# A change to a kernel

A Trainium2 kernel in Tile. Each change is traced through the code before it is run; then its result is given, and at the end why.

## The inputs

From the reference program:

~~~python
D_MODEL = 1024
BATCH = 1
SEQ = 4096
DEPTH = 1
N_MIXERS = 4
EPS = 1e-6
NEG = -1e30
BIG = 1e30
T5_BUCKETS = 32
T5_MAX_DIST = 128
ATTN_HEADS = 16
HEAD_DIM = D_MODEL // ATTN_HEADS
KV_HEADS = 4
GQA = ATTN_HEADS // KV_HEADS
Q_BLOCK = 128
SWA_WINDOW = 128
RWKV_HEAD = 64
RWKV_HEADS = D_MODEL // RWKV_HEAD
RWKV_LORA_W = 64
RWKV_LORA_A = 64
RWKV_GN_EPS = 64e-5
NSA_CMP_LEN = 32
NSA_CMP_STRIDE = 16
NSA_CMP_HIDDEN = 128
NSA_SEL_LEN = 64
NSA_TOPK = 16
NSA_WINDOW = 512
NSA_SEL_QCHUNK = 64
LRU_WIDTH = 1280
LRU_BLOCKS = 16
LRU_BLOCK = LRU_WIDTH // LRU_BLOCKS
LRU_C = 8.0
CONV_WIDTH = 4
kernel_name = "hybrid_swa_rwkv7_nsa_rglru_trunk"
~~~

The reference program's inputs, by name, type and shape:

~~~text
x: float32 [1, 4096, 1024]
t5_table: float32 [32, 16]
norm_g: float32 [1, 1024]
final_g: float32 [1024]
a_w_in: float32 [1, 1024, 2560]
a_sinks: float32 [1, 16]
a_w_out: float32 [1, 1024, 1024]
b_mu: float32 [0, 6, 1024]
b_w_in: float32 [0, 1024, 4096]
b_w0: float32 [0, 1024]
b_w1: float32 [0, 1024, 64]
b_w2: float32 [0, 64, 1024]
b_a0: float32 [0, 1024]
b_a1: float32 [0, 1024, 64]
b_a2: float32 [0, 64, 1024]
b_k_k: float32 [0, 1024]
b_k_a: float32 [0, 1024]
b_r_k: float32 [0, 16, 64]
b_lnx_w: float32 [0, 1024]
b_lnx_b: float32 [0, 1024]
b_w_out: float32 [0, 1024, 1024]
c_w_in: float32 [0, 1024, 3632]
c_cmp_pos_k: float32 [0, 32, 64]
c_cmp_k_w1: float32 [0, 2048, 128]
c_cmp_k_w2: float32 [0, 128, 64]
c_cmp_pos_v: float32 [0, 32, 64]
c_cmp_v_w1: float32 [0, 2048, 128]
c_cmp_v_w2: float32 [0, 128, 64]
c_w_out: float32 [0, 1024, 1024]
d_w_in: float32 [0, 1024, 2560]
d_conv_w: float32 [0, 4, 1280]
d_conv_b: float32 [0, 1280]
d_gate_a_w: float32 [0, 16, 80, 80]
d_gate_a_b: float32 [0, 1280]
d_gate_x_w: float32 [0, 16, 80, 80]
d_gate_x_b: float32 [0, 1280]
d_lambda: float32 [0, 1280]
d_w_out: float32 [0, 1280, 1024]
~~~

## The kernel

This version passes the check below. Parts that the changes do not touch are left out, as marked.

~~~python
import math
from contextlib import ExitStack
import numpy as np
import concourse.bass as bass
import concourse.tile as tile
from concourse import mybir
from concourse._compat import with_exitstack
F32 = mybir.dt.float32
F16 = mybir.dt.float16
I32 = mybir.dt.int32
AF = mybir.ActivationFunctionType
OP = mybir.AluOpType
AX = mybir.AxisListType
T = 4096
D = 1024
H = 16
G = 4
HD = 64
P = 128
KC = D // P
TB = 256
NTB = T // TB
WIN = 128
BUCKETS = 32
MAX_DIST = 128
EPS = 1e-6
BIG = 1e34
SX = 2.0 ** 6
SW = 2.0 ** 6
SQ = 2.0 ** 4
SP = 2.0 ** 10
SY = 2.0 ** 2
SO = 2.0 ** 8
PROJ = SX * SW
SCORE = SQ * SQ * math.sqrt(HD)
YS = SY / (SQ * SP * 2.0 * PROJ)
# ... lines 37 to 48 left out
def tile_swa_block(ctx, tc, x, xt, t5, norm_g, final_g, w_q, w_kv, w_z, sinks, w_out, hot, out):
    nc = tc.nc
    NQ, NKV = H * HD, G * HD
    const = ctx.enter_context(tc.tile_pool(name="const", bufs=1))
    work = ctx.enter_context(tc.tile_pool(name="work", bufs=1))
    start = ExitStack()
    ramp = start.enter_context(tc.tile_pool(name="ramp", bufs=1))
    pools = {}
    def open_attn():
        start.close()
        pools["attn"] = ctx.enter_context(tc.tile_pool(name="attn", bufs=1, reuse_waits="tile"))
    def atile(shape, dt, tag, bufs):
# ... lines 61 to 67 stand in the diff
    nc.vector.memset(mhalf, -0.5)
# ... lines 69 to 84 stand in the diff
    RIGHT = ("11", "t1", "t2", "21", "t3", "22", "t4")
# ... lines 86 to 91 stand in the diff
    wqs = {n: dram.tile([P, 4, 2, 512], F16, name=f"wqs{n}") for n in range(NRES, 7)}
    wzs = {n: dram.tile([P, 4, 2, 512], F16, name=f"wzs{n}") for n in set(LEFT) | set(BLOCKS)}
    wos = {n: dram.tile([P, 4, 2, 512], F16, name=f"wos{n}") for n in set(RIGHT) | set(BLOCKS)}
    def split(hi, lo, f, scale):
        nc.scalar.activation(hi, f, AF.Copy, scale=scale)
        nc.vector.scalar_tensor_tensor(lo, f, scale, hi, op0=OP.mult, op1=OP.subtract)
    def load_kv(kc):
        st = work.tile([P, 512], F32, tag=("q00", "q01", "q10", "q11", "z00", "z01", "z10", "z11")[kc], name="wst",
                       bufs=1)
        nc.sync.dma_start(st, w_kv[kc * P:(kc + 1) * P, :])
        return st
    def load_pair(w, c, st):
# ... lines 104 to 106 left out
    def factor(name, left, st):
        def blk(i, j):
            return st[:, j - 1, (i - 1) * 512:i * 512] if left else st[:, i - 1, (j - 1) * 512:j * 512]
        if name[0] not in "st":
            return blk(int(name[0]), int(name[1]))
        dst, l, r, op = {"s1": ((2, 1), (2, 1), (2, 2), OP.add), "s2": ((2, 1), (2, 1), (1, 1), OP.subtract),
                         "s3": ((1, 1), (2, 2), (2, 1), OP.subtract), "s4": ((1, 2), (1, 2), (2, 1), OP.subtract),
                         "t1": ((1, 2), (1, 2), (1, 1), OP.subtract), "t2": ((1, 2), (2, 2), (1, 2), OP.subtract),
                         "t3": ((1, 1), (1, 2), (1, 1), OP.subtract), "t4": ((2, 1), (2, 1), (1, 2), OP.subtract)}[name]
        nc.gpsimd.tensor_tensor(blk(*dst), blk(*l), blk(*r), op=op)
        return blk(*dst)
    def g_of(name, left, c):
        return gs[:, 4 * int(name[1]) - 4 + c:4 * int(name[1]) - 3 + c] if left else SO
# ... lines 120 to 126 left out
    def plain_z(name, raw):
        w = work.tile([P, 4, 2, 512], F16, tag="ws", name="ws", bufs=3)
        for c in range(4):
            split(w[:, c, 0], w[:, c, 1], factor(name, True, raw[c]), g_of(name, True, c))
        WS["z", name] = w
        nc.scalar.dma_start(wzs[name], w)
    def plain_o(c):
# ... lines 134 to 136 left out
    def sums(w, c, left, to):
        st = work.tile([P, 2, D], F32, tag="xin", name="wst", bufs=1)
        load_pair(w, c, st)
        if left:
            for j in range(2):
                nc.scalar.activation(st[:, j, :], st[:, j, :], AF.Copy, scale=gs[:, 4 * j + c:4 * j + c + 1])
        for n, name in enumerate(LEFT if left else RIGHT):
            if name[0] in "st":
                to(n, name, c, factor(name, left, st))
    def sum_q(n, name, c, f):
        split(wq[n][:, c, 0], wq[n][:, c, 1], f, 1.0)
    def sum_z(n, name, c, f):
        to_dram(wzs[name], c, f, 1.0)
    def sum_o(n, name, c, f):
        to_dram(wos[name], c, f, SO)
    ji = const.tile([P, P], I32, name="ji")
    nc.gpsimd.iota(ji, pattern=[[1, P]], base=0, channel_multiplier=-1)
    ident = const.tile([P, P], F32, name="ident")
    nc.vector.tensor_scalar(ident, ji, 0.0, None, op0=OP.is_equal)
    own_m = const.tile([P, P], F16, name="own_m")
    nc.vector.tensor_scalar(own_m, ji, 0.0, None, op0=OP.is_ge)
    ij = const.tile([P, HD], I32, name="ij")
    for a in range(2):
        nc.gpsimd.iota(ij[a * HD:(a + 1) * HD], pattern=[[-1, HD]], base=0, channel_multiplier=1)
    sel = const.tile([P, HD], I32, name="sel")
    nc.vector.tensor_scalar(sel, ij, 0.0, None, op0=OP.is_ge)
    pre = const.tile([P, 2, P], F32, name="pre")
    nc.vector.memset(pre[:, 0, HD:], -BIG)
    nc.vector.memset(pre[:, 1, :HD], 0.0)
    for r in range(2):
# ... lines 167 to 182 stand in the diff
        for t in range(2):
            nc.tensor.transpose(p[:, t * P:(t + 1) * P], xs[tb, t].to_broadcast([P, P]), ident)
        rows[tb] = p
    def x_scale(tb, i):
        f = xf[tb, i]
        nc.vector.tensor_tensor(f, f, rows[tb][:, None, :].to_broadcast([P, 4, TB]), op=OP.mult)
    XB, XS = {}, {}
    def x_split(tb, i):
        d = work.tile([P, 4, 2, TB], F16, tag=f"xb{i}", name="xb", bufs=1)
# ... lines 192 to 203 stand in the diff
        XS[tb, n] = d
    PASSES = ((0, 0), (0, 1), (1, 0))
    def right_x(tb, name, kc, xi):
        if name[0] == "t":
            return XS[tb, name][:, kc, xi, :]
        i, t = int(name[0]) - 1, int(name[1]) - 1
        return XB[tb, i][:, kc, xi, t * P:(t + 1) * P]
    WS = {}
    def load_s(key, name, src):
        WS[key, name] = work.tile([P, 4, 2, 512], F16, tag="ws", name="ws", bufs=3)
        nc.sync.dma_start(WS[key, name], src)
    def stream(key, name):
        return lambda kc, wi: WS[key, name][:, kc, wi, :]
    def left_q(name):
        n = LEFT.index(name)
        return (lambda kc, wi: wq[n][:, kc, wi, :]) if n < NRES else stream("q", name)
    def left_q_plain(name):
        return lambda kc, wi: wq[HOME[name]][:, kc, wi, :]
    def left_z(name):
        return stream("z", name)
    def product_t(tb, left, right, p, place, fresh):
        for c in range(4):
            k = 0
            for kc in range(4):
                for wi, xi in PASSES:
                    nc.tensor.matmul(place(p, c), left(kc, wi)[:, c * P:(c + 1) * P], right_x(tb, right, kc, xi),
# ... lines 230 to 232 left out
    def place_q(p, c):
        return p.rearrange("p (b s c i) -> p b c s i", b=2, s=2, c=2)[:, c // 2, c % 2]
    def place_z(p, c):
# ... lines 236 to 238 left out
    def proj_k(tb, gp, p):
        k = 0
        for kc in range(KC):
            for wi, xi in PASSES:
                nc.tensor.matmul(p[:, gp * TB:(gp + 1) * TB], wkv[:, kc, wi, gp * P:(gp + 1) * P], xx(tb, xi, kc),
                                 start=k == 0, stop=k == 23)
                k += 1
    Q, V, Z = {}, {}, {}
    K = const.tile([P, 2, 2, 2, P + TB], F16, name="K")
    nc.vector.memset(K[:, :, :, :, TB:], 0.0)
    def copy_m(p, scale):
        m = work.tile([P, 512], F32, tag="mc", name="mc", bufs=4)
        nc.scalar.activation(m, p, AF.Copy, scale=scale)
        return m
    def add_m(p, m):
        c = work.tile([P, 512], F32, tag="cc", name="cc", bufs=2)
        nc.vector.tensor_tensor(c, p, m, op=OP.add)
        return c
    def add_mm(a, b):
        c = work.tile([P, 512], F32, tag="cc", name="cc", bufs=2)
        nc.gpsimd.tensor_tensor(c, a, b, op=OP.add)
        return c
    def done_q(tb, gp, t, f):
        q = work.tile([P, 2, 512], F16, tag=f"q{gp}{t}", name="q", bufs=1)
        for e in range(2):
            own, other = slice(e * HD, (e + 1) * HD), slice((1 - e) * HD, (2 - e) * HD)
# ... lines 265 to 280 stand in the diff
            for wi, xi in PASSES:
                nc.tensor.matmul(p[:, t * TB:(t + 1) * TB], xx(tb, xi, kc)[:, t * P:(t + 1) * P],
# ... lines 283 to 288 stand in the diff
        pv = p.rearrange("p (t f) -> p t f", t=2)
        f = work.tile([P, 2, NKV], F32, tag="vf", name="vf", bufs=2)
        VF[tb] = f
# ... lines 292 to 303 stand in the diff
        nc.vector.tensor_tensor(dv[:, :, 1, :], d, dv[:, :, 0, :], op=OP.subtract)
    def done_z(tb, gp, t, f):
        z = work.tile([P, 512], F32, tag=f"z{gp}{t}", name="z", bufs=1)
        nc.scalar.activation(z, f, AF.Tanh, scale=0.5 / PROJ)
        nc.vector.scalar_tensor_tensor(z, z, 1.0, f, op0=OP.add, op1=OP.mult)
        Z[tb, gp, t] = z
    bias = const.tile([P, H // 2, HD + P], F32, name="bias")
    sink = const.tile([P, G, 2, 2], F32, name="sink")
    gf = const.tile([P, D], F32, name="gf")
    def make_bias():
        th = const.tile([BUCKETS, H], F32, name="th")
        nc.sync.dma_start(th, t5)
        hb = work.tile([BUCKETS, 2 * WIN], F32, tag="mc", name="hb", bufs=4)
        nc.sync.dma_start(hb, hot)
        s1 = const.tile([P, H], F32, name="s1")
        nc.sync.dma_start(s1, bass.AP(tensor=sinks.tensor, offset=sinks.offset, ap=[[0, P], [1, H]]))
        pe = ps("tp", 2)
        nc.tensor.matmul(pe[:H, :2 * WIN], th, hb, start=True, stop=True)
        row = work.tile([H, 2 * WIN], F32, tag="cc", name="row", bufs=2)
        nc.vector.tensor_scalar(row, pe[:H, :2 * WIN], SCORE, None, op0=OP.mult)
        scr = dram.tile([H, HD, 2 * WIN], F32, name="scr")
        nc.sync.dma_start(scr, row[:, None, :].to_broadcast([H, HD, 2 * WIN]))
        for e in range(2):
            src = bass.AP(tensor=scr.tensor, offset=scr.offset + e * HD * 2 * WIN + HD - 1,
                          ap=[[2 * WIN - 1, HD], [2 * HD * 2 * WIN, H // 2], [1, HD + P]])
            nc.sync.dma_start(bias[e * HD:(e + 1) * HD], src)
        nc.sync.dma_start(gf, bass.AP(tensor=final_g.tensor, offset=final_g.offset, ap=[[0, P], [1, D]]))
# ... lines 331 to 344 stand in the diff
                lhs = q[:, e, (2 * hp + r) * P:(2 * hp + r + 1) * P]
                for hl in range(2):
                    k = K[:, e, hl, self.gp]
                    if r == 0:
                        rhs = k[:, self.t * P:self.t * P + 3 * HD]
                    else:
                        a = k[:, self.t * P + 3 * HD:self.t * P + 4 * HD]
# ... lines 352 to 403 stand in the diff
            self.pt[e] = w
            self.pm[e] = atile([P, 2, 512], F16, f"pm{e}", 1)
            nc.vector.tensor_tensor(self.pm[e].rearrange("p l (h q) -> p (l h) q", h=4),
# ... lines 407 to 413 stand in the diff
            else:
                todo = [(self.pt, V[tb] if t else V[tb - 1], 1 - t), (self.pm, DV[tb], t)]
            n = 3 * len(todo)
            k = 0
            for w, v, vt in todo:
                for vi, pi in PASSES:
                    for e in range(2):
                        g = 2 * self.gp + e
                        nc.tensor.matmul(o[e * HD:(e + 1) * HD, :], v[:, vt, vi, g * HD:(g + 1) * HD], w[e][:, pi],
                                         start=k == 0, stop=k == n - 1)
                    k += 1
            self.o = o
        def gate(self):
            y = atile([P, 512], F32, f"y{self.gp}{self.t}", 1)
            nc.vector.scalar_tensor_tensor(y, self.o, YS, Z[self.tb, self.gp, self.t], op0=OP.mult, op1=OP.mult)
            Y[self.tb, self.t, self.gp] = y
    Y = {}
    R = {}
    def load_r(tb):
        r = atile([P, 2, D], F32, "r", 1)
        for t in range(2):
            R[tb, t] = r[:, t, :]
# ... lines 436 to 450 stand in the diff
    def product_o(left, right, p, fresh):
        k = 0
        for c in range(4):
            for wi, yi in PASSES:
                nc.tensor.matmul(p, YO[left][:, yi, c * P:(c + 1) * P], right(c, wi), start=fresh and k == 0,
                                 stop=k == 11, skip_group_check=not fresh)
                k += 1
    def res(tb, t, eh):
        return R[tb, t][:, eh * 512:(eh + 1) * 512]
    CS = 1.0 / (SY * SO)
# ... lines 461 to 478 stand in the diff
        r0 = tb * TB + t * P
# ... lines 480 to 608 stand in the diff
    kv = [load_kv(kc) for kc in range(KC)]
    raw = {}
    for c in range(4):
        st = (work.tile([P, 2, D], F32, tag="ws", name="wst", bufs=3) if c < 3 else
              ramp.tile([P, 2, D], F32, tag="raw3", name="wst", bufs=1))
        raw["q", c] = load_pair(w_q, c, st)
    for c in range(3):
        raw["z", c] = load_pair(w_z, c, ramp.tile([P, 2, D], F32, tag=f"raw{c}", name="wst", bufs=1))
    for i in range(2):
        x_split(0, i)
        for kc in range(4 * i, 4 * i + 4):
            split(wkv[:, kc, 0], wkv[:, kc, 1], kv[kc], gs[:, kc:kc + 1])
    for name in BLOCKS:
        for c in range(4):
# ... lines 623 to 641 stand in the diff
    nc = bacc.Bacc("TRN2", target_bir_lowering=False, num_devices=1, dynamic_dma_scratch_size=1024)
    arrays, args = {}, []
    def give(name, a):
        a = np.ascontiguousarray(a)
        arrays[name] = a
        args.append(nc.dram_tensor(name, a.shape, mybir.dt.from_np(a.dtype), kind="ExternalInput").ap())
    def rows(a):
        return np.asarray(a, np.float32)
    x = rows(inputs["x"]).reshape(T, D)
    w = rows(inputs["a_w_in"]).reshape(D, -1)
    nq, nkv = H * HD, G * HD
    def heads(a):
        return a.reshape(D, 2, 2, H // G, HD).transpose(0, 1, 3, 2, 4).reshape(D, nq)
    give("in_x", x)
    give("in_xt", x.reshape(NTB, TB, KC, P).transpose(0, 3, 2, 1))
# ... lines 657 to 662 left out
    give("in_wo", rows(inputs["a_w_out"]).reshape(2, 2, H // G, HD, D).transpose(0, 2, 1, 3, 4).reshape(nq, D))
    give("in_hot", one_hot_buckets())
    args.append(nc.dram_tensor("out_0", (T, D), F32, kind="ExternalOutput").ap())
# ... lines 666 to 668 left out
    return np.asarray(r.results[0]["out_0"]).reshape(1, T, D)
~~~

## The check

Each version is built for the chip and then run in the instruction-level simulator with its race detector on. The run must end, and the outputs must be finite and agree with the reference within bounds. A version can fail by a data race, a semaphore race, a deadlock, NaN or inf, wrong values, a read of memory that it has not written, or a refusal by the build. The simulator fills memory that was never written with NaN and refuses most reads of bytes that still belong to an earlier tile. Tile gives a tile its slot at its first write; tiles of one tag take their slots in the order in which the code first writes them, while other ready work may be reordered; a deadlock over slots is found when the kernel is built.

## Change 1, to the kernel above

~~~diff
--- before.py
+++ after.py
@@ -61,7 +61,7 @@
         return pools["attn"].tile(shape, dt, tag=tag, name=tag, bufs=bufs)
     psum = ctx.enter_context(tc.tile_pool(name="psum", bufs=1, space=bass.MemoryType.PSUM))
     dram = ctx.enter_context(tc.tile_pool(name="dram", bufs=1, space=bass.MemoryType.DRAM))
-    def ps(tag, bufs, shape=(P, 512), dt=F32):
+    def ps(tag, bufs=1, shape=(P, 512), dt=F32):
         return psum.tile(list(shape), dt, tag=tag, name=tag, bufs=bufs)
     gs = const.tile([P, KC], F32, name="gs")
     mhalf = const.tile([P, 1], F32, name="mhalf")
@@ -69,16 +69,18 @@
     warm = const.tile([P, 1], F32, name="warm")
     nc.scalar.activation(warm, mhalf, AF.Square)
     xin, xf = {}, {}
-    def load_x(tb):
+    def load_xin(tb):
         xi = work.tile([P, 2, D], F32, tag="xin", name="xin", bufs=1)
         for t in range(2):
             xin[tb, t] = xi[:, t, :]
             r0 = tb * TB + t * P
             nc.sync.dma_start(xin[tb, t], x[r0:r0 + P, :])
+    def load_xf(tb):
         for i in range(2):
             xf[tb, i] = work.tile([P, 4, TB], F32, tag="xf", name="xf", bufs=2)
             nc.sync.dma_start(xf[tb, i], xt[tb, :, 4 * i:4 * i + 4, :])
-    load_x(0)
+    load_xin(0)
+    load_xf(0)
     nc.scalar.dma_start(gs, norm_g.rearrange("(c p) -> p c", p=P))
     ORDER = (("11", "X"), ("s1", "Z"), ("s2", "X"), ("12", "W"), ("s3", "X"), ("s4", "Z"), ("22", "X"))
     LEFT = ("11", "s1", "s2", "12", "s3", "s4", "22")
@@ -86,6 +88,7 @@
     PLAIN = {"q": 2, "z": 3, "o": 3}
     BLOCKS = ("11", "12", "21", "22")
     NRES = 6
+    STATIC = 75
     HOME = {"11": 0, "21": 1, "22": 2, "12": 3}
     wq = [const.tile([P, 4, 2, 512], F16, name=f"wq{n}") for n in range(NRES)]
     wkv = const.tile([P, KC, 2, 512], F16, name="wkv")
@@ -167,16 +170,19 @@
         nc.vector.tensor_scalar(pre[:, r, r * HD:(r + 1) * HD], ij, 0.0, -BIG, op0=OP.is_lt, op1=OP.mult)
     nc.vector.tensor_scalar(gs, gs, SW, None, op0=OP.mult)
     xs = {}
-    def junk():
-        return work.tile([P, D], F16, tag="op", name="junk", bufs=4)
-    def x_norm(tb, t):
-        rs = work.tile([P, 1], F32, tag="rs", name="rs", bufs=2)
-        nc.scalar.activation(junk(), xin[tb, t], AF.Square, accum_out=rs)
-        ms = work.tile([P, 1], F32, tag="ms", name="ms", bufs=2)
-        nc.vector.tensor_scalar(ms, rs, 1.0 / (D * SX * SX), EPS / (SX * SX), op0=OP.mult, op1=OP.add)
-        rr = work.tile([P, 1], F32, tag="rr", name="rr", bufs=2)
+    sq = {}
+    def x_square(tb, t):
+        sq[tb, t] = work.tile([P, 1], F32, tag="rs", name="rs", bufs=2)
+        nc.scalar.activation(xin[tb, t], xin[tb, t], AF.Square, accum_out=sq[tb, t])
+    def power(s, scale, eps, tag):
+        ms = work.tile([P, 1], F32, tag=tag + "ms", name="ms", bufs=2)
+        nc.vector.tensor_scalar(ms, s, scale, eps, op0=OP.mult, op1=OP.add)
+        rr = work.tile([P, 1], F32, tag=tag + "rr", name="rr", bufs=2)
         nc.gpsimd.tensor_tensor(rr, ms, mhalf, op=OP.pow)
-        xs[tb, t] = rr
+        return rr
+    def x_factor(tb):
+        for t in range(2):
+            xs[tb, t] = power(sq.pop((tb, t)), 1.0 / (D * SX * SX), EPS / (SX * SX), "x")
     rows = {}
     def x_row(tb):
         p = ps("tp", 2)[:, 0:TB]
@@ -192,12 +198,15 @@
         nc.scalar.activation(d[:, :, 0, :], xf[tb, i], AF.Copy)
         nc.vector.tensor_tensor(d[:, :, 1, :], xf[tb, i], d[:, :, 0, :], op=OP.subtract)
         XB[tb, i] = d
+    def x_blk(tb, i, j):
+        return xf[tb, i - 1][:, :, (j - 1) * P:j * P]
+    SUM = {"t1": ((1, 2), (1, 2), (1, 1)), "t2": ((1, 2), (2, 2), (1, 2)),
+           "t3": ((1, 1), (1, 2), (1, 1)), "t4": ((2, 1), (2, 1), (1, 2))}
     def x_sum(tb, n):
-        b = {(i, j): xf[tb, i - 1][:, :, (j - 1) * P:j * P] for i in (1, 2) for j in (1, 2)}
-        dst, l, r = {"t1": ((1, 2), (1, 2), (1, 1)), "t2": ((1, 2), (2, 2), (1, 2)),
-                     "t3": ((1, 1), (1, 2), (1, 1)), "t4": ((2, 1), (2, 1), (1, 2))}[n]
-        s = b[dst]
-        nc.gpsimd.tensor_tensor(s, b[l], b[r], op=OP.subtract)
+        dst, l, r = (x_blk(tb, *b) for b in SUM[n])
+        nc.gpsimd.tensor_tensor(dst, l, r, op=OP.subtract)
+    def x_sum_split(tb, n):
+        s = x_blk(tb, *SUM[n][0])
         d = work.tile([P, 4, 2, P], F16, tag=f"x{n}", name="xs", bufs=1)
         nc.scalar.activation(d[:, :, 0, :], s, AF.Copy)
         nc.vector.tensor_tensor(d[:, :, 1, :], s, d[:, :, 0, :], op=OP.subtract)
@@ -265,16 +274,16 @@
             nc.scalar.activation(q[own, e], f[own], AF.Copy, scale=SQ / PROJ)
             nc.vector.scalar_tensor_tensor(q[other, e], f[own], SQ / PROJ, q[own, e], op0=OP.mult, op1=OP.subtract)
         Q[tb, gp, t] = q
-    def evac_k(tb, p):
-        nc.vector.tensor_copy(K[:, :, :, :, 0:P], K[:, :, :, :, TB:])
+    def evac_k(tb, p, e):
+        if e == 0:
+            nc.vector.tensor_copy(K[:, :, :, :, 0:P], K[:, :, :, :, TB:])
         pv = p.rearrange("p (g t) -> p g t", g=2)
-        for e in range(2):
-            own, other = slice(e * HD, (e + 1) * HD), slice((1 - e) * HD, (2 - e) * HD)
-            hi, lo = (K[own, e, hl, :, P:] for hl in range(2))
-            nc.scalar.activation(hi, pv[own], AF.Copy, scale=SQ / PROJ)
-            nc.vector.scalar_tensor_tensor(lo, pv[own], SQ / PROJ, hi, op0=OP.mult, op1=OP.subtract)
-            nc.scalar.activation(K[other, e, 0, :, P:], pv[own], AF.Copy, scale=SQ / PROJ)
-            nc.vector.tensor_copy(K[other, e, 1, :, P:], lo)
+        own, other = slice(e * HD, (e + 1) * HD), slice((1 - e) * HD, (2 - e) * HD)
+        hi, lo = (K[own, e, hl, :, P:] for hl in range(2))
+        nc.scalar.activation(hi, pv[own], AF.Copy, scale=SQ / PROJ)
+        nc.vector.scalar_tensor_tensor(lo, pv[own], SQ / PROJ, hi, op0=OP.mult, op1=OP.subtract)
+        nc.scalar.activation(K[other, e, 0, :, P:], pv[own], AF.Copy, scale=SQ / PROJ)
+        nc.vector.tensor_copy(K[other, e, 1, :, P:], lo)
     def proj_v(tb, t, p):
         k = 0
         for kc in range(KC):
@@ -283,6 +292,7 @@
                                  wkv[:, kc, wi, NKV:], start=k == 0, stop=k == 23)
                 k += 1
     VF, DV = {}, {}
+    DF = {}
     def evac_v(tb, p):
         v = work.tile([P, 2, 2, NKV], F16, tag="v", name="v", bufs=2)
         V[tb] = v
@@ -292,12 +302,17 @@
         nc.scalar.activation(f, pv, AF.Copy, scale=SQ / PROJ)
         nc.scalar.activation(v[:, :, 0, :], pv, AF.Copy, scale=SQ / PROJ)
         nc.vector.scalar_tensor_tensor(v[:, :, 1, :], pv, SQ / PROJ, v[:, :, 0, :], op0=OP.mult, op1=OP.subtract)
+    def diff_v(tb):
+        f = VF[tb]
         d = work.tile([P, 2, NKV], F32, tag="mc", name="df", bufs=4)
         if tb:
             nc.gpsimd.tensor_tensor(d[:, 0], f[:, 0], VF[tb - 1][:, 1], op=OP.subtract)
         else:
             nc.gpsimd.tensor_copy(d[:, 0], f[:, 0])
         nc.gpsimd.tensor_tensor(d[:, 1], f[:, 1], f[:, 0], op=OP.subtract)
+        DF[tb] = d
+    def split_dv(tb):
+        d = DF.pop(tb)
         dv = work.tile([P, 2, 2, NKV], F16, tag="dv", name="dv", bufs=2)
         DV[tb] = dv
         nc.scalar.activation(dv[:, :, 0, :], d, AF.Copy)
@@ -331,14 +346,17 @@
         s4 = s1.rearrange("p (g c e) -> p g c e", g=G, c=2)
         for e in range(2):
             for r in range(2):
-                nc.vector.tensor_scalar(sink[e * HD:(e + 1) * HD, :, r, :], s4[e * HD:(e + 1) * HD, :, :, e], SCORE,
+                nc.vector.tensor_scalar(sink[e * HD:(e + 1) * HD, :, r, :], s4[e * HD:(e + 1) * HD, :, :, e], -1.0,
                                         None, op0=OP.mult)
     class Pair:
         def __init__(self, tb, gp, t):
             self.tb, self.gp, self.t = tb, gp, t
             self.first = tb == 0 and t == 0
-            self.s, self.pt, self.pm = {}, {}, {}
-        def scores(self, e, r):
+            self.s, self.pt, self.pm, self.c = {}, {}, {}, None
+        def scores(self, e):
+            for r in range(2):
+                self.half(e, r)
+        def half(self, e, r):
             q = Q[self.tb, self.gp, self.t]
             s = ps("s", 2, (P, 2, 256))
             for hp in range(2):
@@ -352,52 +370,51 @@
                         rhs = bass.AP(tensor=a.tensor, offset=a.offset, ap=[a.ap[0], [-HD, 3], [1, HD]])
                     nc.tensor.matmul(s[:, hp, 0:3 * HD], lhs, rhs, start=hl == 0, stop=hl == 1)
             self.s[e, r] = s
-        def post(self, e, r):
-            g, s = 2 * self.gp + e, self.s.pop((e, r))
-            if e == 0 and r == 0:
-                self.c = atile([P, 8, P], F32, "c", 2)
+        def post(self, e):
+            g = 2 * self.gp + e
+            if not self.c:
+                self.c = atile([P, 8, P + 1], F32, "c", 2)
                 self.m = work.tile([P, 8], F32, tag="m", name="m", bufs=3)
-            dst, src = (s[:, :, 0:HD], s[:, :, 2 * HD:3 * HD]) if r == 0 else (s[:, :, 2 * HD:3 * HD], s[:, :, 0:HD])
-            nc.vector.copy_predicated(dst, sel[:, None, :].to_broadcast([P, 2, HD]), src)
-            for hp in range(2):
-                u = 4 * e + 2 * r + hp
-                b = bias[:, 2 * g + hp, (1 - r) * HD:(1 - r) * HD + P]
-                sv = s[:, hp, r * HD:r * HD + P]
+                self.l = work.tile([P, 8], F32, tag="l", name="l", bufs=3)
+                sk = sink[:, 2 * self.gp:2 * self.gp + 2].rearrange("p g r c -> p (g r c)")
+                nc.gpsimd.tensor_copy(self.c[:, :, P], sk)
+            for r in range(2):
+                s = self.s.pop((e, r))
+                dst, src = s[:, :, 0:HD], s[:, :, 2 * HD:3 * HD]
+                if r:
+                    dst, src = src, dst
+                nc.vector.copy_predicated(dst, sel[:, None, :].to_broadcast([P, 2, HD]), src)
+                for hp in range(2):
+                    u = 4 * e + 2 * r + hp
+                    b = bias[:, 2 * g + hp, (1 - r) * HD:(1 - r) * HD + P]
+                    sv = s[:, hp, r * HD:r * HD + P]
+                    cu = self.c[:, u, :P]
+                    if self.first:
+                        nc.vector.tensor_tensor(cu, sv, b, op=OP.add)
+                        sv, b = cu, pre[:, r, :]
+                    nc.vector.tensor_tensor_reduce(out=cu, in0=sv, in1=b, scale=-1.0 / SCORE,
+                                                   scalar=sink[:, g, r, hp:hp + 1], op0=OP.add, op1=OP.min,
+                                                   accum_out=self.m[:, u:u + 1])
+        def exps(self, e):
+            for u in range(4 * e, 4 * e + 4):
                 cu = self.c[:, u, :]
-                if self.first:
-                    nc.vector.tensor_tensor(cu, sv, b, op=OP.add)
-                    sv, b = cu, pre[:, r, :]
-                nc.vector.tensor_tensor_reduce(out=cu, in0=sv, in1=b, scale=1.0, scalar=-3e38, op0=OP.add,
-                                               op1=OP.max, accum_out=self.m[:, u:u + 1])
-        def exps(self):
-            sk = sink[:, 2 * self.gp:2 * self.gp + 2].rearrange("p g r c -> p (g r c)")
-            mx = work.tile([P, 8], F32, tag="mx", name="mx", bufs=3)
-            nc.vector.tensor_tensor(mx, self.m, sk, op=OP.max)
-            nm = work.tile([P, 8], F32, tag="nm", name="nm", bufs=3)
-            nc.vector.tensor_scalar(nm, mx, -1.0 / SCORE, None, op0=OP.mult)
-            dd = work.tile([P, 8], F32, tag="dd", name="dd", bufs=3)
-            nc.vector.tensor_tensor(dd, sk, mx, op=OP.subtract)
-            l = work.tile([P, 8], F32, tag="l", name="l", bufs=3)
-            for u in range(8):
-                cu = self.c[:, u, :]
-                nc.scalar.activation(cu, cu, AF.Exp, bias=nm[:, u:u + 1], scale=1.0 / SCORE, accum_out=l[:, u:u + 1])
-            es = work.tile([P, 8], F32, tag="es", name="es", bufs=3)
-            nc.scalar.activation(es, dd, AF.Exp, scale=1.0 / SCORE)
-            self.l, self.es = l, es
-        def normalise(self):
-            ls = work.tile([P, 8], F32, tag="ls", name="ls", bufs=3)
-            nc.vector.tensor_tensor(ls, self.l, self.es, op=OP.add)
-            rl = work.tile([P, 8], F32, tag="rl", name="rl", bufs=3)
-            nc.vector.reciprocal(rl, ls)
-            for u in range(8):
-                cu = self.c[:, u, :]
-                nc.scalar.activation(cu, cu, AF.Copy, scale=rl[:, u:u + 1])
+                nc.scalar.activation(cu, cu, AF.Exp, bias=self.m[:, u:u + 1], scale=-1.0,
+                                     accum_out=self.l[:, u:u + 1])
+        def normalise(self, e):
+            rl = work.tile([P, 4], F32, tag="rl", name="rl", bufs=3)
+            nc.vector.reciprocal(rl, self.l[:, 4 * e:4 * e + 4])
+            for u in range(4):
+                cu = self.c[:, 4 * e + u, :P]
+                if u % 2:
+                    nc.scalar.activation(cu, cu, AF.Copy, scale=rl[:, u:u + 1])
+                else:
+                    nc.vector.tensor_scalar(cu, cu, rl[:, u:u + 1], None, op0=OP.mult)
         def turn(self, e):
             p = ps("tp", 2)
             pv = p.rearrange("p (h q) -> p h q", h=4)
             for u in range(4):
                 r, hp = divmod(u, 2)
-                nc.tensor.transpose(pv[:, 2 * hp:2 * hp + 2, r * HD:(r + 1) * HD], self.c[:, 4 * e + u, :], ident)
+                nc.tensor.transpose(pv[:, 2 * hp:2 * hp + 2, r * HD:(r + 1) * HD], self.c[:, 4 * e + u, :P], ident)
             w = atile([P, 2, 512], F16, f"pt{e}", 1)
             nc.scalar.activation(w[:, 0], p, AF.Copy, scale=SP)
             nc.vector.scalar_tensor_tensor(w[:, 1], p, SP, w[:, 0], op0=OP.mult, op1=OP.subtract)
@@ -407,7 +424,7 @@
                                     w.rearrange("p l (h q) -> p (l h) q", h=4),
                                     own_m[:, None, :].to_broadcast([P, 8, P]), op=OP.mult)
         def values(self):
-            o = ps("o", 1)
+            o = ps("o")
             tb, t = self.tb, self.t
             if self.first:
                 todo = [(self.pm, V[tb], 0)]
@@ -436,15 +453,13 @@
             r0 = tb * TB + t * P
             nc.sync.dma_start(R[tb, t], x[r0:r0 + P, :])
     YO = {}
+    YSUM = {"s1": ((1, 0), (1, 0), (1, 1), OP.add), "s2": ((1, 0), (1, 0), (0, 0), OP.subtract),
+            "s4": ((0, 1), (0, 1), (1, 0), OP.subtract), "s3": ((1, 0), (1, 1), (1, 0), OP.subtract)}
+    def sum_y(tb, name):
+        dst, l, r, op = YSUM[name]
+        nc.gpsimd.tensor_tensor(Y[(tb, *dst)], Y[(tb, *l)], Y[(tb, *r)], op=op)
     def split_y(tb, name):
-        if name[0] == "s":
-            dst, l, r, op = {"s1": ((1, 0), (1, 0), (1, 1), OP.add), "s2": ((1, 0), (1, 0), (0, 0), OP.subtract),
-                             "s3": ((0, 0), (1, 1), (1, 0), OP.subtract),
-                             "s4": ((0, 1), (0, 1), (1, 0), OP.subtract)}[name]
-            s = Y[(tb, *dst)]
-            nc.gpsimd.tensor_tensor(s, Y[(tb, *l)], Y[(tb, *r)], op=op)
-        else:
-            s = Y[tb, int(name[0]) - 1, int(name[1]) - 1]
+        s = Y[(tb, *YSUM[name][0])] if name in YSUM else Y[tb, int(name[0]) - 1, int(name[1]) - 1]
         YO[name] = work.tile([P, 2, 512], F16, tag="op", name="yo", bufs=4)
         nc.scalar.activation(YO[name][:, 0], s, AF.Copy)
         nc.vector.tensor_tensor(YO[name][:, 1], s, YO[name][:, 0], op=OP.subtract)
@@ -461,18 +476,15 @@
     def add_p(tb, t, eh, p):
         r = res(tb, t, eh)
         nc.vector.scalar_tensor_tensor(r, p, CS, r, op0=OP.mult, op1=OP.add)
-    def add_c(tb, t, eh, p):
+    def add_c(tb, t, eh, m):
         r = res(tb, t, eh)
-        nc.gpsimd.tensor_tensor(r, r, copy_m(p, CS), op=OP.add)
-    def out_norm(tb, t):
-        r = R[tb, t]
-        ss = work.tile([P, 1], F32, tag="ss", name="ss", bufs=2)
-        nc.scalar.activation(junk(), r, AF.Square, accum_out=ss)
-        ms = work.tile([P, 1], F32, tag="oms", name="oms", bufs=2)
-        nc.vector.tensor_scalar(ms, ss, 1.0 / D, EPS, op0=OP.mult, op1=OP.add)
-        rr = work.tile([P, 1], F32, tag="orr", name="orr", bufs=2)
-        nc.gpsimd.tensor_tensor(rr, ms, mhalf, op=OP.pow)
-        R[tb, t, "rr"] = rr
+        nc.gpsimd.tensor_tensor(r, r, m, op=OP.add)
+    def out_square(tb, t):
+        junk = work.tile([P, D], F16, tag="cc", name="junk", bufs=2)
+        sq["o", tb, t] = work.tile([P, 1], F32, tag="ss", name="ss", bufs=2)
+        nc.scalar.activation(junk, R[tb, t], AF.Square, accum_out=sq["o", tb, t])
+    def out_factor(tb, t):
+        R[tb, t, "rr"] = power(sq.pop(("o", tb, t)), 1.0 / D, EPS, "o")
     def out_store(tb, t):
         r = R[tb, t]
         nc.vector.scalar_tensor_tensor(r, r, R[tb, t, "rr"], gf, op0=OP.mult, op1=OP.mult)
@@ -480,129 +492,172 @@
         nc.sync.dma_start(out[r0:r0 + P, :], r)
     SLOTS = 25
     total = SLOTS * (NTB + 1) + 30
-    first = [[] for _ in range(total)]
-    before = [[] for _ in range(total)]
-    main = [[] for _ in range(total)]
-    after = [[] for _ in range(total)]
-    def at(where, s, f, *a):
-        where[s].append(lambda: f(*a))
+    PHASES = ("bank", "attn", "sum", "split", "soft", "load", "main", "scores")
+    work_of = [{n: [] for n in PHASES} for _ in range(total)]
+    def at(phase, s, f, *a):
+        work_of[s][phase].append(lambda: f(*a))
     banks = {}
-    def filler(s, key, f, evac):
-        def go(a):
-            if a == 0:
-                banks[key] = ps("pj", 3)
-            f(a, banks[key])
-        at(main, s, go, 0)
-        at(main, s + 1, go, 1)
-        at(before, s + 2, lambda: evac(banks.pop(key)))
-    def chain(slots, key, f, steps):
+    def bank(key, name):
+        banks[key] = ps(f"p{name}")
+        return banks[key]
+    def filler(slots, key, name, f, evac):
+        at("main", slots[0], lambda: f(0, bank(key, name)))
+        at("main", slots[1], lambda: f(1, banks[key]))
+        for i, e in enumerate(evac):
+            at("bank", slots[1] + 1 + i, lambda e=e: e(banks[key]))
+    def chain(slots, key, names, f, steps):
         def go(n):
-            b = ORDER[n][1]
-            if n in (0, 1, 3):
-                banks[key, b] = ps("pj", 3)
-            f(n, banks[key, b])
+            b = "XZW".index(ORDER[n][1])
+            p = bank((key, b), names[b]) if n in (0, 1, 3) else banks[key, b]
+            f(n, p)
         for n, s in enumerate(slots):
-            at(main, s, go, n)
-            at(before, s + 1, lambda n=n: steps[n](banks[key, ORDER[n][1]]))
-    def chain_t(slots, tb, key, left, place, done):
+            at("main", s, go, n)
+            at("bank", s + 1, lambda n=n: steps[n](banks[key, "XZW".index(ORDER[n][1])]))
+    def chain_t(S, tb, key, names, left, place, done):
         keep = {}
-        def m(name):
+        k = key
+        def copy(name):
             return lambda p: keep.update({name: copy_m(p, 1.0)})
-        def u3(p):
-            done(tb, 1, 1, add_mm(copy_m(p, 1.0), keep["m5"]))
-        steps = [m("m1"), m("m5"), m("u2"), lambda p: done(tb, 0, 0, add_m(p, keep["m1"])), u3,
-                 lambda p: done(tb, 0, 1, add_m(p, keep["u2"])), lambda p: done(tb, 1, 0, p)]
-        chain(slots, (key, tb),
+        def add(name, m):
+            return lambda p: keep.update({name: add_m(p, keep[m])})
+        steps = [copy("m1"), copy("m5"), copy("u2"), add("11", "m1"), copy("u3"), add("12", "u2"),
+                 lambda p: done(tb, 1, 0, p)]
+        chain(S[k], (key, tb), names,
               lambda n, p: product_t(tb, left(LEFT[n]), RIGHT[n], p, place, n in (0, 1, 3)), steps)
-    def plain(slots, key, f, done):
-        slots = list(slots) + [slots[-1]]
+        at("sum", S[k + "p22"], lambda: keep.update({"22": add_mm(keep["u3"], keep["m5"])}))
+        for gp, t in ((0, 0), (0, 1), (1, 1)):
+            at("split", S[f"{k}s{gp + 1}{t + 1}"], lambda gp=gp, t=t: done(tb, gp, t, keep[f"{gp + 1}{t + 1}"]))
+    def plain(slots, key, names, f, done):
         for b, (i, j) in enumerate(((1, 1), (1, 2), (2, 1), (2, 2))):
             def go(k, b=b, i=i, j=j):
                 if k == 1:
-                    banks[key, b] = ps("pj", 3)
+                    bank((key, b), names[b])
                 f(i, j, k, banks[key, b], k == 1)
             for k in (1, 2):
-                at(main, slots[2 * b + k - 1], go, k)
-            at(before, slots[2 * b + 1] + 1, lambda b=b, i=i, j=j: done(i - 1, j - 1, banks[key, b]))
-    def plain_t(slots, tb, key, left, place, done):
-        plain(slots, (key, tb),
+                at("main", slots[2 * b + k - 1], go, k)
+            at("bank", slots[2 * b + 1] + 1, lambda b=b, i=i, j=j: done(i - 1, j - 1, banks[key, b]))
+    def plain_t(slots, tb, key, names, left, place, done):
+        plain(slots, (key, tb), names,
               lambda i, j, k, p, fresh: product_t(tb, left(f"{i}{k}"), f"{k}{j}", p, place, fresh),
               lambda gp, t, p: done(tb, gp, t, p))
-    PLAN = {"q": range(0, 7), "k": 7, "v": 9, "z": range(11, 18), "pairs": (11, 17, 23, 29), "out": range(43, 50)}
-    FIRST = dict(PLAN, k=0, v=2, q=range(4, 11), z=range(11, 18), pairs=(18, 22, 27, 31))
-    LAST = dict(PLAN, pairs=(11, 14, 17, 20), out=range(31, 38))
-    for tb in range(NTB):
+    STEADY = {
+        "q": (0, 1, 3, 5, 6, 4, 9), "k": (7, 8), "v": (10, 12), "z": (11, 13, 14, 15, 17, 16, 20),
+        "o": (43, 44, 46, 48, 49, 47, 52),
+        "qplain": (0, 1, 2, 3, 4, 5, 6, 6), "zplain": (11, 13, 14, 15, 16, 17, 20, 20),
+        "oplain": (43, 44, 46, 47, 48, 49, 50, 50),
+        "qp22": 12, "qs11": 7, "qs12": 12, "qs22": 13, "vd": 14, "dv": 19,
+        "zp22": 20, "zs11": 17, "zs12": 29, "zs22": 29,
+        "op": (49, 47, 52, 53), "on": (53, 55), "om": (54, 57), "os": (55, 58), "res": 40,
+        "ysum": {"s1": 40, "s2": 43, "s4": 44, "s3": 46},
+        "ysplit": {"11": 40, "s1": 41, "12": 43, "s2": 44, "s4": 45, "s3": 47, "22": 49},
+        "yplain": {"11": 40, "12": 41, "21": 44, "22": 45},
+        "pairs": {(0, 0): (11, 12, 14, 15, 20, 13, 14, 17, 20, 22, 24, 25),
+                  (1, 0): (17, 18, 21, 26, 28, 20, 21, 23, 24, 26, 30, 31),
+                  (0, 1): (22, 23, 25, 30, 33, 24, 25, 27, 29, 32, 35, 38),
+                  (1, 1): (26, 27, 31, 34, 36, 30, 31, 33, 34, 36, 38, 39)},
+        "xload": 5, "xq": (11, 12), "xm": 13, "xr": 14, "xscale": (15, 17), "xsplit": (16, 19),
+        "xsum": {"t1": 17, "t2": 23, "t3": 25, "t4": 26}, "xsumsplit": {"t1": 22, "t2": 24, "t3": 26, "t4": 28},
+    }
+    SHORT = (0, 1, 2, 3, 5, 2, 3, 4, 5, 7, 8, 9)
+    def moved(pairs, by):
+        return {p: tuple(s + d for s in v) for (p, v), d in zip(pairs.items(), by)}
+    FIRST = dict(STEADY, k=(0, 1), v=(2, 3), qplain=(4, 5, 6, 7, 8, 9, 10, 10), vd=5, dv=6,
+                 zplain=(11, 12, 13, 14, 15, 16, 17, 17), xload=8, pairs=moved(STEADY["pairs"], (7, 5, 4, 2)))
+    LAST = dict(STEADY, vd=13, dv=15, zs12=18, zp22=19, zs22=20,
+                pairs={p: tuple(s + d for d in SHORT) for p, s in zip(STEADY["pairs"], (11, 14, 17, 20))},
+                o=(31, 32, 33, 35, 36, 34, 37), op=(32, 33, 34, 37), on=(37, 38), om=(37, 38), os=(38, 39), res=28,
+                ysum={"s1": 30, "s2": 31, "s4": 32, "s3": 33},
+                ysplit={"11": 29, "s1": 30, "12": 31, "s2": 31, "s4": 32, "s3": 34, "22": 34})
+    def block(tb):
         s0 = SLOTS * tb
-        plan = {0: FIRST, NTB - 1: LAST}.get(tb, PLAN)
-        slots = [s0 + s for s in plan["q"]]
-        if tb < PLAIN["q"]:
-            plain_t(slots, tb, "q", left_q_plain, place_q, done_q)
+        plan = {0: FIRST, NTB - 1: LAST}.get(tb, STEADY)
+        def there(v):
+            if isinstance(v, dict):
+                return {k: there(a) for k, a in v.items()}
+            return tuple(s0 + s for s in v) if isinstance(v, tuple) else s0 + v
+        S = {k: there(v) for k, v in plan.items()}
+        isplain = {n: tb < m for n, m in PLAIN.items()}
+        if isplain["q"]:
+            plain_t(S["qplain"], tb, "q", "cabc" if tb == 0 else "abca", left_q_plain, place_q, done_q)
         else:
             for n in range(NRES, 7):
-                at(before, slots[n] - 3, load_s, "q", LEFT[n], wqs[n])
-            chain_t(slots, tb, "q", left_q, place_q, done_q)
-        filler(s0 + plan["k"], ("k", tb), lambda a, p, tb=tb: proj_k(tb, a, p), lambda p, tb=tb: evac_k(tb, p))
-        filler(s0 + plan["v"], ("v", tb), lambda a, p, tb=tb: proj_v(tb, a, p), lambda p, tb=tb: evac_v(tb, p))
-        slots = [s0 + s for s in plan["z"]]
-        if tb < PLAIN["z"]:
-            for b, s in zip(BLOCKS, (-4, -3, 0, 2)):
+                at("load", S["q"][n] - 4, load_s, "q", LEFT[n], wqs[n])
+            chain_t(S, tb, "q", "abc", left_q, place_q, done_q)
+        filler(S["k"], ("k", tb), "a" if tb == 0 else "b", lambda a, p: proj_k(tb, a, p),
+               [lambda p, e=e: evac_k(tb, p, e) for e in range(2)])
+        filler(S["v"], ("v", tb), "b" if tb == 0 else "c", lambda a, p: proj_v(tb, a, p), [lambda p: evac_v(tb, p)])
+        at("sum", S["vd"], diff_v, tb)
+        at("split", S["dv"], split_dv, tb)
+        if isplain["z"]:
+            slots = S["zplain"]
+            for b, s in zip(BLOCKS, (slots[0] - 4, slots[0] - 3, slots[4] - 4, slots[5] - 4)):
                 if tb:
-                    at(before, slots[0] + s, load_s, "z", b, wzs[b])
-            plain_t(slots, tb, "z", left_z, place_z, done_z)
+                    at("load", s, load_s, "z", b, wzs[b])
+            plain_t(slots, tb, "z", "abca" if tb == 0 else "baba", left_z, place_z, done_z)
         else:
-            for n in range(7):
-                at(before, slots[n] - 4, load_s, "z", LEFT[n], wzs[LEFT[n]])
-            chain_t(slots, tb, "z", left_z, place_z, done_z)
-        for (gp, t), s in zip(((0, 0), (1, 0), (0, 1), (1, 1)), plan["pairs"]):
+            for n, s in enumerate(S["z"]):
+                at("load", s - 4, load_s, "z", LEFT[n], wzs[LEFT[n]])
+            chain_t(S, tb, "z", "bac", left_z, place_z, done_z)
+        for (gp, t), (sc0, po0, ex0, no0, tu0, sc1, po1, ex1, no1, tu1, va, ga) in S["pairs"].items():
             pr = Pair(tb, gp, t)
-            s += s0
-            for i, (e, r) in enumerate(((0, 0), (1, 0), (0, 1), (1, 1))):
-                at(after, s + i // 2 * 2, pr.scores, e, r)
-                at(first, s + i // 2 * 2 + 1, pr.post, e, r)
-            at(first, s + 3, pr.exps)
-            at(first, s + 5, pr.normalise)
-            at(first, s + 7, pr.turn, 0)
-            at(first, s + 8, pr.turn, 1)
-            at(first, s + 10, pr.values)
-            at(first, s + 10, pr.gate)
-        out0 = s0 + plan["out"][0]
-        slots = range(out0, out0 + 7)
-        if tb < PLAIN["o"]:
-            for n, b in enumerate(("11", "21", "12", "22") * 2):
-                at(before, out0 + n - 3, load_s, ("o", n), b, wos[b])
-            for b, s in zip(BLOCKS, (-2, -1, 2, 3)):
-                at(before, out0 + s, split_y, tb, b)
-            plain(slots, ("o", tb),
+            for e, (sc, po, ex, no, tu) in enumerate(((sc0, po0, ex0, no0, tu0), (sc1, po1, ex1, no1, tu1))):
+                at("scores", sc, pr.scores, e)
+                at("attn", po, pr.post, e)
+                at("soft", ex, pr.exps, e)
+                at("soft", no, pr.normalise, e)
+                at("attn", tu, pr.turn, e)
+            at("attn", va, pr.values)
+            at("attn", ga, pr.gate)
+        if isplain["o"]:
+            slots = S["oplain"]
+            for n, (b, s) in enumerate(zip(("11", "21", "12", "22") * 2, slots)):
+                at("load", s - 4, load_s, ("o", n), b, wos[b])
+            for b, s in S["yplain"].items():
+                at("split", s, split_y, tb, b)
+            plain(slots, ("o", tb), "cbac" if tb + 1 < PLAIN["z"] else "cabc",
                   lambda i, j, k, p, fresh: product_o(f"{i}{k}", stream(("o", 4 * i + 2 * j + k - 7), f"{k}{j}"), p,
                                                       fresh),
-                  lambda t, eh, p, tb=tb: add_p(tb, t, eh, p))
+                  lambda t, eh, p: add_p(tb, t, eh, p))
         else:
-            for n in range(7):
-                at(before, out0 + n - 4, load_s, "o", RIGHT[n], wos[RIGHT[n]])
-                at(before, out0 + n - 2, split_y, tb, LEFT[n])
-            steps = [lambda p, tb=tb: add_c(tb, 0, 0, p), lambda p, tb=tb: add_c(tb, 1, 1, p),
-                     lambda p, tb=tb: add_c(tb, 0, 1, p), lambda p, tb=tb: add_p(tb, 0, 0, p),
-                     lambda p, tb=tb: add_c(tb, 1, 1, p), lambda p, tb=tb: add_p(tb, 0, 1, p),
-                     lambda p, tb=tb: add_p(tb, 1, 0, p)]
-            chain(slots, ("o", tb),
-                  lambda n, p: product_o(LEFT[n], stream("o", RIGHT[n]), p, n in (0, 1, 3)), steps)
-        at(before, out0 - 3, load_r, tb)
+            for n, s in enumerate(S["o"]):
+                at("load", s - 4, load_s, "o", RIGHT[n], wos[RIGHT[n]])
+            for n, s in S["ysum"].items():
+                at("sum", s, sum_y, tb, n)
+            for n, s in S["ysplit"].items():
+                at("split", s, split_y, tb, n)
+            keep = {}
+            def copy(name):
+                return lambda p: keep.update({name: copy_m(p, CS)})
+            steps = [copy(0), copy(1), copy(2), lambda p: add_p(tb, 0, 0, p), copy(3), lambda p: add_p(tb, 0, 1, p),
+                     lambda p: add_p(tb, 1, 0, p)]
+            chain(S["o"], ("o", tb), "cab", lambda n, p: product_o(LEFT[n], stream("o", RIGHT[n]), p, n in (0, 1, 3)),
+                  steps)
+            for i, (t, eh) in enumerate(((0, 0), (1, 1), (0, 1), (1, 1))):
+                at("sum", S["op"][i], lambda i=i, t=t, eh=eh: add_c(tb, t, eh, keep[i]))
+        at("load", S["res"], load_r, tb)
         for t in range(2):
-            at(before, out0 + 6 + t, out_norm, tb, t)
-            at(before, out0 + 7 + t, out_store, tb, t)
+            at("soft", S["on"][t], out_square, tb, t)
+            at("soft", S["om"][t], out_factor, tb, t)
+            at("split", S["os"][t], out_store, tb, t)
         if tb + 1 < NTB:
-            at(before, s0 + (6 if tb else 10), load_x, tb + 1)
+            at("load", S["xload"], load_xin, tb + 1)
+            at("load", S["xload"], load_xf, tb + 1)
             for t in range(2):
-                at(before, s0 + (9 if tb else 11), x_norm, tb + 1, t)
-            at(before, s0 + 11, x_row, tb + 1)
+                at("soft", S["xq"][t], x_square, tb + 1, t)
+            at("soft", S["xm"], x_factor, tb + 1)
+            at("attn", S["xr"], x_row, tb + 1)
             for i in range(2):
-                at(before, s0 + 12 + i, x_scale, tb + 1, i)
-            for s, f, a in ((14, x_split, 0), (16, x_sum, "t1"), (18, x_split, 1), (19, x_sum, "t2"), (21, x_sum, "t3"),
-                            (23, x_sum, "t4")):
-                if f is x_split or tb + 1 >= min(PLAIN["q"], PLAIN["z"]):
-                    at(before, s0 + s, f, tb + 1, a)
+                at("split", S["xscale"][i], x_scale, tb + 1, i)
+                at("split", S["xsplit"][i], x_split, tb + 1, i)
+            if tb + 1 >= min(PLAIN["q"], PLAIN["z"]):
+                for n in SUM:
+                    at("sum", S["xsum"][n], x_sum, tb + 1, n)
+                    at("split", S["xsumsplit"][n], x_sum_split, tb + 1, n)
+    for tb in range(NTB):
+        block(tb)
     for t in range(2):
-        x_norm(0, t)
+        x_square(0, t)
+    x_factor(0)
     x_row(0)
     for i in range(2):
         x_scale(0, i)
@@ -623,19 +678,24 @@
             plain_q(name, c, raw["q", c])
     raw["z", 3] = load_pair(w_z, 3, ramp.tile([P, 2, D], F32, tag="raw3", name="wst", bufs=1))
     for n, name in enumerate(BLOCKS):
-        at(before, (6, 7, 9, 11)[n], lambda name=name: plain_z(name, [raw["z", c] for c in range(4)]))
-    at(before, 8, make_bias)
-    at(first, 18, open_attn)
-    at(before, 12, lambda: nc.sync.dma_start(wqs[6], wq[HOME["22"]]))
+        at("split", (6, 7, 9, 11)[n], lambda name=name: plain_z(name, [raw["z", c] for c in range(4)]))
+    at("load", 8, make_bias)
+    work_of[18]["bank"].insert(0, open_attn)
+    at("load", 12, lambda: nc.sync.dma_start(wqs[6], wq[HOME["22"]]))
     for c in range(4):
-        at(before, (18, 22, 25, 28)[c], plain_o, c)
-        at(before, SLOTS + (10, 13, 16, 19)[c], sums, w_q, c, True, sum_q)
-        at(before, 2 * SLOTS + (10, 13, 16, 19)[c], sums, w_z, c, True, sum_z)
-        at(before, 3 * SLOTS + (10, 13, 16, 19)[c], sums, w_out, c, False, sum_o)
-    for s in range(total):
-        for fs in (first[s], before[s], main[s], after[s]):
-            for f in fs:
-                f()
+        at("split", (18, 22, 25, 28)[c], plain_o, c)
+        at("soft", SLOTS + (13, 17, 21, 25)[c], sums, w_q, c, True, sum_q)
+        at("soft", 2 * SLOTS + (13, 17, 21, 25)[c], sums, w_z, c, True, sum_z)
+        at("soft", 3 * SLOTS + (13, 17, 21, 25)[c], sums, w_out, c, False, sum_o)
+    def emit(slots):
+        for s in slots:
+            for n in PHASES:
+                for f in work_of[s][n]:
+                    f()
+    emit(range(STATIC))
+    with tc.manual_schedule(engines={mybir.EngineType.PE, mybir.EngineType.Activation, mybir.EngineType.DVE,
+                                     mybir.EngineType.Pool}):
+        emit(range(STATIC, total))
 def kernel(**inputs):
     import concourse.bacc as bacc
     from concourse.bass_utils import run_bass_kernel_spmd
~~~

### Trace

1. Hunks in order.
- `ps` gains a default `bufs=1`.
- `load_x` splits into `load_xin` and `load_xf` (tags `xin`, `xf`).
- `STATIC = 75` is added.
- `x_norm` becomes `x_square` (in place in `xin`), `power` and `x_factor`.
- `x_sum` splits into a Pool part and an ACT/DVE part.
- `evac_k` runs per `e`; `evac_v` gives up `diff_v` (tag `mc`) and `split_dv`.
- `sink` is scaled by -1. `Pair` keeps negated scores in `c` of width P+1, and the sink is column P.
- `o` uses the default one buffer.
- `YSUM` gives s3 another destination.
- `junk` moves from tag `op` to tag `cc`, bufs 2.
- The slot lists become `PHASES`. The `pj` banks become `pa`, `pb`, `pc` with one buffer each.
- The plan STEADY replaces PLAN, and FIRST and LAST are rewritten.
- Slots 75 and up are emitted under `tc.manual_schedule` for PE, Activation, DVE and Pool.

2. `x_square` destroys `xin`. Does anything read x from it afterwards? The projections read `xf`, and the residual is loaded anew by `load_r`. The tag has one buffer: block 1 loads at 30, squares at 36 and 37, runs sums at 38, 42, 46 and 50, and the next load is at 55. Nothing overlaps.

3. Signs in softmax. `post` forms c = -(s+b)/SCORE and m = min(c, -sink). Exp with `scale=-1.0, bias=m` gives exp((s+b)/SCORE - max). Column P holds -sink, so its exponential is exp(sink - max), and `accum_out` sums all 129 columns. That equals the old `l + es`. The reciprocal of `l` is the right factor, and `turn` reads only `:P`. Column P is written by the Pool copy before Exp. The arithmetic holds.

4. `YSUM`: s1 = Y10+Y11, s2 = s1-Y00, s4 = Y01-s2, s3 = Y11-s2, the last now stored over s2. Are s2's readers earlier? Steady: s2 is summed at 43 and split at 44, s4 is summed at 44, and s3 at 46. LAST: 31, 31, 32, 33. `12` is split at 43 (31 in LAST), before s4 overwrites it at 44 (32). Values are right.

5. Tag `mc`, bufs 4, in a steady block modulo 25:
- q: m1 1 to 6, m5 2 to 12, u2 4 to 5, u3 7 to 12.
- df: 14 to 19.
- z: m1 12 to 16, m5 14 to 20, u2 15 to 17, u3 18 to 20.
- o copies: 19 to 24, 20 to 22, 22 to 27, 25 to 28.

The peak is four, at slots 2, 15, 16, 19 and 20. It just fits.

6. Tag `ws`, bufs 3, for steady chains: each load stands at its use minus 4. Allocation order therefore follows use order, and a late slot merely delays a DMA on SP, which is not in the manual set. No cycle arises there.

7. Tag `cc`, bufs 2. Its tiles are `add_m`, `add_mm`, `row` in `make_bias` and now `junk = work.tile([P, D], F16, tag="cc", name="junk", bufs=2)`. For block 3, s0 = 75, the first z chain (`PLAIN["z"]` is 3):
- `z` slots (11, 13, 14, 15, 17, 16, 20). Step n=3 makes "11" in bank slot 75+16 = 91, and done_z reads it at `zs11` = 92.
- Step n=5 makes "12" at 75+17 = 92, in phase "bank". Its reader is `zs12` = 75+29 = 104, phase "split".
- `zp22` makes "22" in `add_mm` at 75+20 = 95, phase "sum". Its reader is `zs22` = 104, phase "split".

From slot 95 to the split phase of slot 104 both `cc` slots are held.

8. Is another `cc` tile asked for in that range? `at("soft", S["on"][t], out_square, tb, t)` with steady `on` = (53, 55). Block 2 is STEADY with s0 = 50, so `out_square(2, 0)` is emitted at 103, phase "soft". Its ACT Square writes `junk`, the first write of a third `cc` tile. The two live tiles are released only after `done_z(3, 0, 1)` and `done_z(3, 1, 1)` at 104.

9. Could another order save it? `done_z` begins with `nc.scalar.activation(z, f, AF.Tanh, ...)` on ACT. Slot 103 is above STATIC, and ACT is in the set given to `manual_schedule`, so its program order is kept: Square at 103, Tanh at 104. Square waits for a `cc` slot, the slot waits for Tanh, and Tanh stands behind Square on the same engine. A free-pool choice does not help, since both slots are occupied. The builder meets this cycle when it allocates slots. Before the change `junk` used tag `op` and no manual order was fixed.

10. Does the pattern repeat? Every steady block from 3 on has z12 and z22 held to s0+29, against the previous block's Square at s0+28. The second Square, at s0+30, finds one q tile only and would pass.

11. Tag `r`, bufs 1, at the tail. Block 14 (s0 350) has `om` 57, giving Pool `pow` at 407 "soft", and `os` 58, giving the store at 408. Block 15 (s0 375) has `res` 28, giving `load_r` at 403, and `op[0]` 32, giving Pool `add_c(15, 0, 0)` at 407 "sum". The phase "sum" precedes "soft" on Pool. `add_c` needs the new R. With whole-tile release that needs the old tile's store at 408, which needs the `pow` behind it. This is a second cycle of the same kind, met later, and it depends on release being per tile.

12. Tag `op`, bufs 4, in LAST: at slot 34 the live tiles are 12 (used at 35), s4 (used in main 34), s3 and 22, exactly four, with s2 freed by its product at 33. From a free pool this fits.

13. Weighing. The softmax rewrite, the Winograd sums, `mc` and `xin` all close. The `cc` cycle at slots 103/104 holds on any schedule that keeps ACT in program order, and it arises while slots are assigned, before any value could be compared. The `r` cycle at 407 is later and somewhat less certain. The forecast is a deadlock over slots found in the build.

Verdict before the run: it deadlocks (chance of passing: 6 in 100).

### Result

The version deadlocked.

~~~text
DeadlockException: Deadlock detected!
Tile r_7092 (needed by I-7093, InstDMACopy from kernel.py::454) is waiting for a slot of tag 'r' (without tag= or offset=, a tile's tag is its name) of pool 'attn' (bufs=1); all of that tag's slots are held by r_5587.
Tile ws_6756 (needed by I-6757, InstDMACopy from kernel.py::223) is waiting for a slot of tag 'ws' (without tag= or offset=, a tile's tag is its name) of pool 'work' (bufs=3); all of that tag's slots are held by ws_6449, ws_6600, ws_6684.
Tile xin_7895 (needed by I-7896, InstDMACopy from kernel.py::77) is waiting for a slot of tag 'xin' (without tag= or offset=, a tile's tag is its name) of pool 'work' (bufs=1); all of that tag's slots are held by xin_6451.
Tile junk_6306 (needed by I-6308, InstActivation from kernel.py::485) is waiting for a slot of tag 'cc' of pool 'work' (bufs=2); all of that tag's slots are held by cc_5697, cc_5852.
Tile xf_7898 (needed by I-7899, InstDMACopy from kernel.py::81) is waiting for a slot of tag 'xf' (without tag= or offset=, a tile's tag is its name) of pool 'work' (bufs=2); all of that tag's slots are held by xf_6454, xf_6456.
If the tiles on a line above must be live at the same time, raise bufs= for their tag or give some of them another tag.
  line 726, in kernel: with tile.TileContext(nc, schedule_with_timeline_sim=True) as tc:
~~~

## Trying a fix

Steps 7 to 9 found this fault: `junk_6306` at `I-6308` waits for tag 'cc', whose two slots are held by `cc_5697` and `cc_5852`; the other tags' lines are likely stalls behind it. The cycle on `r` that step 11 describes is mended too.

~~~diff
--- before.py
+++ after.py
@@ -547,5 +547,5 @@
         "oplain": (43, 44, 46, 47, 48, 49, 50, 50),
         "qp22": 12, "qs11": 7, "qs12": 12, "qs22": 13, "vd": 14, "dv": 19,
-        "zp22": 20, "zs11": 17, "zs12": 29, "zs22": 29,
+        "zp22": 20, "zs11": 17, "zs12": 18, "zs22": 21,
         "op": (49, 47, 52, 53), "on": (53, 55), "om": (54, 57), "os": (55, 58), "res": 40,
         "ysum": {"s1": 40, "s2": 43, "s4": 44, "s3": 46},
@@ -566,5 +566,5 @@
     LAST = dict(STEADY, vd=13, dv=15, zs12=18, zp22=19, zs22=20,
                 pairs={p: tuple(s + d for d in SHORT) for p, s in zip(STEADY["pairs"], (11, 14, 17, 20))},
-                o=(31, 32, 33, 35, 36, 34, 37), op=(32, 33, 34, 37), on=(37, 38), om=(37, 38), os=(38, 39), res=28,
+                o=(31, 32, 33, 35, 36, 34, 37), op=(34, 34, 34, 37), on=(37, 38), om=(37, 38), os=(38, 39), res=28,
                 ysum={"s1": 30, "s2": 31, "s4": 32, "s3": 33},
                 ysplit={"11": 29, "s1": 30, "12": 31, "s2": 31, "s4": 32, "s3": 34, "22": 34})
~~~

Both `cc` tiles are now read by slot 21, before the Squares at 28 and 30. The `z01` and `z11` tiles are free by then, their gates falling at 13 and 14. In the last block `add_c` starts at 409, after the store at 408; three copies wait in `mc`, below its four. No buffer is added. The tag used by the left-out `to_dram` and the values never yet compared remain the risk. Chance of passing: 77 in 100.

The patched version passed the check.

The run confirms that the two hunks together close the fault that stopped the build; the patched version was not run on a chip. The patch cures it and keeps `junk` in `cc`, the manual order and every buffer count. It gives up the late place of two `done_z` calls and holds back two `add_c` calls at the tail; the third stays at 34. The `LAST` hunk was not tested alone, so its need is not proven.

## Why change 1 failed

Under `tc.manual_schedule` each engine in the set given to it keeps code order, so on such an engine the first write of a tile must not wait for a slot whose release needs, directly or through other engines, a later instruction of the same engine. The manual order comes from the code, and the build's message bears it out. Before the change `junk` was outside `cc`, `done_z` read its `cc` tile in the step that made it, and no engine's order was fixed. For `r` the wait leaves Pool and comes back to it: the tail's Pool add needs a load whose slot waits for the old tile's store, and that store needs a later Pool `pow`.

On a chip. The build stops while the instructions are being ordered, so no program exists and nothing reaches a chip.

The trace in hindsight. The forecast was right, and steps 7 to 9 decided it. Step 9's premise that Activation keeps code order under `manual_schedule` rested on the name; the result supports it. Step 11's tail cycle recounts, but it was not run by itself. The `r` tiles in the message are likely those of blocks 3 and 2, not of the tail. The patched version has neither cycle: `zs12` and `zs22` free both `cc` tiles before the next Square, and `op=(34, 34, 34, 37)` puts the last block's first `add_c` at 409, after the store. Steps 5 and 12 recount at four tiles for `mc` and `op`.

To carry over. When a manual order is fixed, or a tile moves to another tag or slot under one, list every live tile of that tag at the new tile's first write. Then follow what must happen before a slot is free, and ask whether that chain, through any engine or DMA, reaches an instruction that stands later on an engine where one is already waiting for the new tile.
